# A change to a kernel

A Trainium2 kernel in Tile for eight cores. Each change is traced through the code before it is run; then its result is given, and at the end why.

## The inputs

From the reference program:

~~~python
D_MODEL = 1024
BATCH = 1
SEQ = 1024
DEPTH = 2
GRID_W = 64
N_MIXERS = 2
NA_HEADS = 16
NA_HEAD_DIM = D_MODEL // NA_HEADS
NA_KH = 8
NA_KW = 16
DA_HEADS = 8
DA_HEAD_DIM = D_MODEL // (2 * DA_HEADS)
Q_BLOCK = 128
T5_BUCKETS = 32
T5_MAX_DIST = 128
D_FF = 2816
CONV_WIDTH = 3
PLE_DIM = 256
N_NORMS = 5
N_A_LAYERS = (DEPTH + 1) // 2
N_B_LAYERS = DEPTH // 2
EPS = 1e-6
kernel_name = "hybrid_natten_diffattn_convglu_encoder"
_drawn_inputs = setup_float32
def setup_float32(seed: int = 0) -> dict:
    key = jax.random.key(0)
    ks = jax.random.split(key, 20)
    f32 = jnp.float32
    D, F = D_MODEL, D_FF
    nrm = lambda k, s: jax.random.normal(k, s, f32)
    return {
        'x': nrm(ks[0], (BATCH, SEQ, D)),
        'p': nrm(ks[1], (DEPTH, BATCH, SEQ, PLE_DIM)),
        'norm_g': 1.0 + 0.05 * nrm(ks[2], (DEPTH, N_NORMS, D)),
        'na_w_qkv': nrm(ks[3], (N_A_LAYERS, D, 3 * D)) * D ** -0.5,
        'na_rpb': 0.1 * nrm(ks[4], (N_A_LAYERS, NA_HEADS, 2 * NA_KH - 1, 2 * NA_KW - 1)),
        'na_w_o': nrm(ks[5], (N_A_LAYERS, D, D)) * D ** -0.5,
        'da_w_qkv': nrm(ks[6], (N_B_LAYERS, D, 3 * D)) * D ** -0.5,
        'da_lambda': 0.1 * nrm(ks[7], (N_B_LAYERS, 4, DA_HEAD_DIM)),
        'da_subln_g': 1.0 + 0.05 * nrm(ks[8], (N_B_LAYERS, 2 * DA_HEAD_DIM)),
        'da_w_o': nrm(ks[9], (N_B_LAYERS, D, D)) * D ** -0.5,
        't5_table': 0.1 * nrm(ks[10], (T5_BUCKETS, DA_HEADS)),
        'ffn_w_in': nrm(ks[11], (DEPTH, D, 2 * F)) * D ** -0.5,
        'ffn_conv_w': nrm(ks[12], (DEPTH, CONV_WIDTH, F)) * CONV_WIDTH ** -0.5,
        'ffn_conv_b': 0.02 * nrm(ks[13], (DEPTH, F)),
        'ffn_w_out': nrm(ks[14], (DEPTH, F, D)) * F ** -0.5,
        'ple_w_gate': nrm(ks[15], (DEPTH, D, D)) * D ** -0.5,
        'ple_w_proj': nrm(ks[16], (DEPTH, PLE_DIM, D)) * PLE_DIM ** -0.5,
    }
def setup_float32(seed=0):
    import zlib
    import numpy as np
    out = dict(_drawn_inputs(seed))
    spreads = {}
    factors = {'t5_table': 3.679, 'ffn_conv_b': 3.834}
    for name, (base, spread) in spreads.items():
        noise = np.random.default_rng([zlib.crc32(name.encode()), seed]).standard_normal(out[name].shape)
        drawn = base * np.exp(spread * noise) if base else spread * noise
        out[name] = __import__('jax').numpy.asarray(drawn.astype(out[name].dtype))
    for name, factor in factors.items():
        out[name] = (out[name] * factor).astype(out[name].dtype)
    return out
def setup_inputs():
    return {k: jnp.asarray(v).astype(jnp.bfloat16) for k, v in setup_float32(0).items()}
~~~

## The kernel

This version passes the check below. Parts that the changes do not touch are left out, as marked.

~~~python
from contextlib import ExitStack
import numpy as np
from concourse import bass, mybir
from concourse.libnrt import PhysicalAddress, get_dma_mask_from_physical
BF = mybir.dt.bfloat16
F32 = mybir.dt.float32
A = mybir.AluOpType
AF = mybir.ActivationFunctionType
GROUP = [list(range(8))]
D = 1024
NCH = 11
EPS = 1e-6
LAMBDA_INIT = 0.8 - 0.6 * float(np.exp(-0.3))
NEG = -1.0e30
T5_RUNS = [(-1023, 15), (-90, 14), (-63, 13), (-45, 12), (-31, 11), (-22, 10), (-15, 9), (-11, 8), (-7, 7),
           (-6, 6), (-5, 5), (-4, 4), (-3, 3), (-2, 2), (-1, 1), (0, 0), (1, 17), (2, 18), (3, 19), (4, 20),
           (5, 21), (6, 22), (7, 23), (8, 24), (12, 25), (16, 26), (23, 27), (32, 28), (46, 29), (64, 30), (91, 31)]
def input_shard_spec():
    c8 = ("core_a", "core_b", "hbm")
    return {
        "p": (None, None, c8, None),
        "na_rpb": (None, c8, None, None),
        "t5_table": (None, c8),
        "ffn_conv_w": (None, None, "hbm"),
        "ffn_conv_b": (None, "hbm"),
        "ffn_w_out": (None, "hbm", None),
    }
def _np_bf16(a):
    import ml_dtypes
    return np.asarray(a, dtype=np.float32).astype(ml_dtypes.bfloat16)
def _onehot():
    oh = np.zeros((32, 2048), np.float32)
    ends = [r for r, _ in T5_RUNS[1:]] + [1024]
    for (s, b), e in zip(T5_RUNS, ends):
        oh[b, s + 1023:e + 1023] = 1.0
    return oh
def _mask():
    qc = 63 - np.arange(64)
    cs = np.clip(qc - 8, 0, 48)
    kc = np.arange(64)
    ok = (kc[None] >= cs[:, None]) & (kc[None] < cs[:, None] + 16)
    m = np.where(ok, 0.0, NEG).astype(np.float32)
    return np.concatenate([m, m], 0)
def kernel(tc, ins, outs):
    nc = tc.nc
    pid = nc.partition_id()
# ... lines 47 to 49 left out
    x_d = ins["x"]
    identity_d = nc.inline_tensor(_np_bf16(np.eye(128)), name="c_ident")
# ... lines 52 to 54 left out
    rpb_s = nc.dram_tensor("rpb_s", [1, 1088], BF)
    t5_s = nc.dram_tensor("t5_s", [1, 2304], BF)
    with ExitStack() as es:
        cp = es.enter_context(tc.sbuf_pool(name="const", bufs=1))
# ... lines 59 to 63 left out
        xall = b16.tile([128, 8, 1024], BF, name="xall", tag="b16")
        wqkv0 = cp.tile([128, 8, 3, 128], BF, name="wqkv0")
        wqkv1 = cp.tile([128, 8, 3, 128], BF, name="wqkv1")
        ident = cp.tile([128, 128], BF, name="ident")
        flip = cp.tile([128, 128], BF, name="flip")
        mask = cp.tile([128, 64], BF, name="mask")
        prm = [cp.tile([128, 128], BF, name=f"prm{l}") for l in range(2)]
        zero = cp.tile([1, 96], BF, name="zero")
        neghalf = cp.tile([128, 8], F32, name="neghalf")
        def load_prm(l, eng):
            eng.dma_start(out=prm[l][88:128, :], in_=ins["norm_g"][l].rearrange("n (k p) -> (n k) p", p=128))
            eng.dma_start(out=prm[l][0:33, :], in_=ins["ffn_conv_w"][l].rearrange("t (j p) -> (t j) p", p=128))
            eng.dma_start(out=prm[l][33:44, :], in_=ins["ffn_conv_b"][l].rearrange("(j p) -> j p", p=128))
        def load_qkv(w, src, j):
            nc.sync.dma_start(out=w[:, :, j, :],
                              in_=src[0, :, bass.ds(pid * 128 + j * 1024, 128)].rearrange("(k p) c -> p k c", p=128))
        nc.gpsimd.memset(zero[:], 0.0)
        for l in range(2):
            nc.gpsimd.memset(prm[l][:], 0.0)
        nc.gpsimd.memset(neghalf[:], -0.5)
        for t in range(2):
            nc.sync.dma_start(out=xall[:, t, :], in_=x_d[0, t * 128:(t + 1) * 128, :])
        nc.scalar.dma_start(out=rpb_s[0, 64:994], in_=ins["na_rpb"][0].rearrange("h r c -> (h r c)"))
        nc.scalar.dma_start(out=rpb_s[:, 0:64], in_=zero[:, 0:64])
        nc.scalar.dma_start(out=rpb_s[:, 994:1088], in_=zero[:, 0:94])
        nc.scalar.dma_start(out=ident[:], in_=identity_d[:, :])
        load_qkv(wqkv0, ins["na_w_qkv"], 1)
        for t in range(2, 4):
            nc.sync.dma_start(out=xall[:, t, :], in_=x_d[0, t * 128:(t + 1) * 128, :])
        load_prm(0, nc.sync)
        load_qkv(wqkv0, ins["na_w_qkv"], 0)
        nc.sync.dma_start(out=mask[:], in_=mask_d[:, :])
        tg = [wk.tile([128, 468], BF, name=f"tg{h}", tag="wT") for h in range(2)]
        te = cp.tile([128, 2, 14, 64], BF, name="te", tag="te")
        ti = [cp.tile([128, 9, 64], BF, name=f"ti{h}") for h in range(2)]
        for h in range(2):
            for rho in range(2):
                src = bass.AP(tensor=rpb_s, offset=(h * 15 + 1 - rho) * 31 + 16, ap=[[1, 64], [1, 467]])
                nc.sync.dma_start(out=tg[h][(1 - rho) * 64:(2 - rho) * 64, 0:467], in_=src)
        load_qkv(wqkv0, ins["na_w_qkv"], 2)
        for t in range(4, 8):
            nc.sync.dma_start(out=xall[:, t, :], in_=x_d[0, t * 128:(t + 1) * 128, :])
        nc.sync.dma_start(out=flip[:], in_=flip_d[:, :])
        def make_table(h):
            a = tg[h][:, 0:64]
            win = bass.AP(tensor=a.tensor, offset=a.offset, ap=[list(a.ap[0]), [31, 14], [1, 64]])
            nc.gpsimd.tensor_tensor(out=te[:, h], in0=win,
                                    in1=mask[:].unsqueeze(1).to_broadcast([128, 14, 64]), op=A.add)
        def make_table2(h):
            nc.gpsimd.tensor_copy(ti[h][:], te[:, h, 2:11, :])
            nc.gpsimd.memset(ti[h][64:128, 8, :], NEG)
            nc.gpsimd.memset(ti[h][0:64, 0, :], NEG)
        xres = ap_.tile([128, 1024], BF, name="xres", tag="xres")
        gb = [[None, None], [None, None]]
        def load_gb(l):
            for i, n in enumerate((1, 3)):
                g = cp.tile([128, 1024], BF, name=f"gb{l}{i}", tag=f"gb{i}")
                nc.sync.dma_start(out=g[:], in_=ins["norm_g"][l, n:n + 1, :].to_broadcast([128, 1024]))
                gb[l][i] = g
        def load_big(src):
            ts = []
            for q in range(4):
                t = wp.tile([128, 2, 1024], BF, name="wff", tag="wff")
                nc.sync.dma_start(out=t[:], in_=src[256 * q:256 * (q + 1), :].rearrange("(k p) c -> p k c", p=128))
                ts.append(t)
            return ts
        def load_win(l, cols):
            t = wp.tile([128, 8, 256], BF, name="wff", tag="wff")
            at = 0
            for c0, n in cols:
                nc.sync.dma_start(out=t[:, :, at:at + n],
                                  in_=ins["ffn_w_in"][l, :, bass.ds(par * 1408 + c0, n)]
                                  .rearrange("(k p) c -> p k c", p=128))
                at += n
            return t
        def load_wout(l, g):
            n = 2 if g < 5 else 1
            t = wp.tile([128, 2, 1024], BF, name="wff", tag="wff")
            nc.sync.dma_start(out=t[:, 0:n, :], in_=ins["ffn_w_out"][l, 256 * g:256 * g + 128 * n, :]
                              .rearrange("(k p) c -> p k c", p=128))
            return t
        def load_tail1(l, wo_src):
            w = {}
            w["wo"] = load_big(wo_src)
            w["proj"] = wp.tile([128, 2, 1024], BF, name="wff", tag="wff")
            nc.sync.dma_start(out=w["proj"][:], in_=ins["ple_w_proj"][l].rearrange("(k p) c -> p k c", p=128))
            w["p"] = cp.tile([128, 256], BF, name=f"p{l}", tag="p")
            nc.sync.dma_start(out=w["p"][:], in_=ins["p"][l, 0])
            val, gate = {}, {}
            for kind, g in (("v", 0), ("v", 1), ("v", 2), ("g", 0), ("g", 1), ("v", 3), ("g", 2), ("v", 4), ("g", 3),
                            ("g", 4)):
                t = load_win(l, [((2816 if kind == "v" else 0) + 256 * g, 256)])
                for i in range(2):
                    (val if kind == "v" else gate)[2 * g + i] = t[:, :, i * 128:(i + 1) * 128]
            t = load_win(l, [(1280, 128), (2816 + 1280, 128)])
            gate[10], val[10] = t[:, :, 0:128], t[:, :, 128:256]
            w["val"], w["gate"] = val, gate
            return w
        def load_tail2(l, w):
            w["out"] = [load_wout(l, g) for g in range(6)]
            w["plegate"] = load_big(ins["ple_w_gate"][l])
        W0 = load_tail1(0, ins["na_w_o"][0])
        nc.sync.dma_start(out=xres[:], in_=x_d[0, bass.ds(pid * 128, 128), :])
        load_gb(0)
        for j in range(3):
            load_qkv(wqkv1, ins["da_w_qkv"], j)
        load_prm(1, nc.sync)
        t5 = cp.tile([128, 4], BF, name="t5")
        nc.gpsimd.memset(t5[:], 0.0)
        oh = cp.tile([128, 512], BF, name="oh")
        for q in range(4):
            nc.sync.dma_start(out=t5[32 * q:32 * q + 32, q:q + 1], in_=ins["t5_table"][:, :])
            nc.sync.dma_start(out=oh[32 * q:32 * q + 32, :], in_=onehot_d[:, 512 * q:512 * q + 512])
        lam = cp.tile([128, 4, 64], BF, name="lam")
        nc.sync.dma_start(out=lam[:], in_=ins["da_lambda"].rearrange("o a d -> o (a d)").to_broadcast([128, 256]))
        sg = cp.tile([128, 1], BF, name="sg")
        nc.sync.dma_start(out=sg[:], in_=ins["da_subln_g"].rearrange("o d -> d o"))
        S32 = 1.0 / 32.0
        def sq_act(src, acc, scale=S32):
            n = src.shape[-1]
            jk = wk.tile([128, 1024], BF, name="jkA", tag="jkA", bufs=1)
            nc.scalar.activation(jk[:, 0:n], src, AF.Square, scale=scale, accum_out=acc)
        def sq_dve(src, acc, scale, init):
            n = src.shape[-1]
            jk = ap_.tile([128, 1024], BF, name="jkD", tag="pp")
            nc.vector.tensor_tensor_reduce(out=jk[:, 0:n], in0=src, in1=src, scale=scale, scalar=init,
                                           op0=A.mult, op1=A.add, accum_out=acc)
        def pow_sum(a, b):
            w = a.shape[-1]
            s = st.tile([128, w], F32, name="psum_", tag=f"psum{w}")
            nc.gpsimd.tensor_tensor(out=s[:], in0=a, in1=b, op=A.add)
            r = st.tile([128, w], F32, name="prs", tag=f"prs{w}")
            nc.gpsimd.tensor_tensor(out=r[:], in0=s[:], in1=neghalf[:, 0:w], op=A.pow)
            return r
        def pow_eps(a, eps):
            w = a.shape[-1]
            s = st.tile([128, w], F32, name="psum_", tag=f"psum{w}")
            nc.gpsimd.tensor_scalar(out=s[:], in0=a, scalar1=eps, scalar2=None, op0=A.add)
            r = st.tile([128, w], F32, name="prs", tag=f"prs{w}")
            nc.gpsimd.tensor_tensor(out=r[:], in0=s[:], in1=neghalf[:, 0:w], op=A.pow)
            return r
        prmT = []
        def make_prm(l, pt):
            nc.tensor.transpose(pt[:, 0:128], prm[l][:], ident[:])
            t = cp.tile([128, 128], F32, name=f"prmT{l}")
            nc.vector.tensor_copy(t[:], pt[:, 0:128])
            prmT.append(t)
        def gcols(l, n, k, m=1):
            return prmT[l][:, 88 + n * 8 + k:88 + n * 8 + k + m]
        def hilo(r, w):
            hi = st.tile([128, w], BF, name="hi", tag=f"hi{w}")
            nc.vector.tensor_copy(hi[:], r)
            lo = st.tile([128, w], BF, name="lo", tag=f"lo{w}")
            nc.vector.tensor_tensor(out=lo[:], in0=r, in1=hi[:], op=A.subtract)
            return hi, lo
        def spread(dst, hi, lo, w):
            for t in range(w):
                for n, x in enumerate((hi, lo)):
                    nc.tensor.matmul(dst[:, t, :], lhsT=x[:, t:t + 1].to_broadcast([128, 128]), rhs=ident[:],
                                     start=(n == 0), stop=(n == 1))
        def rev(ap):
            return ap.rearrange("p (c j) -> p c j", j=128)[:, :, ::-1]
        def evac_q(dst, pq, rb):
            nc.vector.scalar_tensor_tensor(out=dst.rearrange("p (c j) -> p c j", j=128), in0=rev(pq), scalar=0.125,
                                           in1=rev(rb), op0=A.mult, op1=A.mult)
        QT = ap_.tile([128, 1024], BF, name="QT", tag="QT")
        KT = ap_.tile([128, 1024], BF, name="KT", tag="KT")
        V = ap_.tile([128, 8, 128], BF, name="V", tag="V")
        hT = b16.tile([128, 8, 1024], BF, name="hT", tag="b16")
        osend = ap_.tile([128, 8, 128], BF, name="osend0", tag="osend")
        class Nat:
            def __init__(self, c, tiles):
                self.c, self.tiles = c, tiles
                if c < 2:
                    self.r0, self.nr, self.joff = 0, 8, 6 - 2 * c
                elif c >= 6:
                    self.r0, self.nr, self.joff = 8, 8, 14 - 2 * c
                else:
                    self.r0, self.nr, self.joff = 2 * c - 4, 9, None
                self.nk, self.k0 = self.nr * 64, self.r0 * 64
                self.E, self.PT = [None, None], [None, None]
                self.sm = st.tile([128, 2], F32, name="sm", tag="sm2")
            def scores(self):
                c, nk, k0 = self.c, self.nk, self.k0
                self.S = [self.tiles("S") for _ in range(2)]
                for n0 in range(0, nk, 512):
                    n1 = min(nk, n0 + 512)
                    for h in range(2):
                        nc.tensor.matmul(self.S[h][:, n0:n1], lhsT=QT[h * 64:(h + 1) * 64, c * 128:(c + 1) * 128],
                                         rhs=KT[h * 64:(h + 1) * 64, k0 + n0:k0 + n1], start=True, stop=True)
            def soft(self, h):
                nk = self.nk
                bias = ti[h][:] if self.joff is None else te[:, h, self.joff:self.joff + 8, :]
                sb = wk.tile([128, 576], F32, name="sb", tag="sb1")
                nm = st.tile([128, 1], F32, name="nm", tag="nm")
                nc.vector.tensor_tensor_reduce(out=sb[:, 0:nk], in0=self.S[h][:, 0:nk],
                                               in1=bias.rearrange("p r c -> p (r c)"), scale=-1.0, scalar=3.0e38,
                                               op0=A.add, op1=A.min, accum_out=nm[:])
                E = wk.tile([128, 576], BF, name="E", tag="E", bufs=2)
                nc.scalar.activation(E[:, 0:nk], sb[:, 0:nk], AF.Exp, bias=nm[:], scale=-1.0,
                                     accum_out=self.sm[:, h:h + 1])
                self.E[h] = E
            def turn(self, h, cpy):
                nk, E = self.nk, self.E[h]
                pt = self.tiles("pt")
                PT = wk.tile([128, 5, 128], BF, name="PT", tag="PT")
# ... lines 270 to 278 left out
            def values(self):
# ... lines 280 to 282 left out
                for h in range(2):
                    PT = self.PT[h]
# ... lines 285 to 291 left out
                rr = st.tile([128, 2], F32, name="rr", tag="rr")
                nc.vector.reciprocal(out=rr[:], in_=self.sm[:])
                o = wk.tile([128, 128], BF, name="o", tag="o")
# ... lines 295 to 299 left out
        with tc.psum_pool(name="psA", bufs=2, reuse_waits="tile") as ps:
            def trt(name="tr"):
                return ps.tile([128, 512], BF, name=name, tag="tr", bufs=2)
            def ft(name="f"):
                return ps.tile([128, 512], F32, name=name, tag="f", bufs=6)
            def tilesA(kind):
                return trt() if kind == "pt" else ft()
            make_prm(0, trt())
            rs, pks = [], []
            def squares(half):
                ss = st.tile([128, 4], F32, name="ss", tag="ss4")
                return ss
            def evac(k, half, pt):
                dst = hT[:, k, half * 512:(half + 1) * 512]
                if k % 2 == 0:
                    nc.scalar.activation(dst, pt[:], AF.Copy, scale=gcols(0, 0, k))
                else:
                    nc.vector.tensor_scalar(out=dst, in0=pt[:], scalar1=gcols(0, 0, k), scalar2=None, op0=A.mult)
            def turn_x(half, ks):
                for k in ks:
                    pt = trt()
                    for t4 in range(4):
                        nc.tensor.transpose(pt[:, t4 * 128:(t4 + 1) * 128],
                                            xall[:, half * 4 + t4, k * 128:(k + 1) * 128], ident[:])
                    evac(k, half, pt)
            def proj(half, j):
                sl = slice(half * 512, (half + 1) * 512)
                p = ft()
                for k in range(8):
                    nc.tensor.matmul(p[:], lhsT=wqkv0[:, k, j, :], rhs=hT[:, k, sl], start=(k == 0), stop=(k == 7))
                return p
            def projv(half):
                pv = ft()
                for t4 in range(4):
                    t = half * 4 + t4
                    for k in range(8):
                        nc.tensor.matmul(pv[:, t4 * 128:(t4 + 1) * 128], lhsT=hT[:, k, t * 128:(t + 1) * 128],
                                         rhs=wqkv0[:, k, 2, :], start=(k == 0), stop=(k == 7))
                return pv
            def rnorm(half, ss):
                r = pow_eps(ss[:], EPS)
                hi, lo = hilo(r[:], 4)
                return r, hi, lo
            def spread_r(half, hi, lo):
                rb_p = ft()
                spread(rb_p[:].rearrange("p (t q) -> p t q", t=4), hi, lo, 4)
                rb = wk.tile([128, 512], F32, name="rb", tag="t2")
                nc.scalar.copy(rb[:], rb_p[:])
                return rb
            def evac_v(half, pv, r):
                for t4 in range(4):
                    nc.scalar.activation(V[:, half * 4 + t4, :], pv[:, t4 * 128:(t4 + 1) * 128], AF.Copy,
                                         scale=r[:, t4:t4 + 1])
            ss = st.tile([128, 4], F32, name="ss", tag="ss4")
            sq_act(xall[:, 0, :], ss[:, 0:1])
            sq_dve(xall[:, 1, :], ss[:, 1:2], 1.0 / D, 0.0)
            sq_act(xall[:, 2, :], ss[:, 2:3])
            turn_x(0, range(8))
            sq_dve(xall[:, 3, :], ss[:, 3:4], 1.0 / D, 0.0)
            r, hi, lo = rnorm(0, ss)
            make_table(0)
            make_table(1)
            pk = proj(0, 1)
            pq = proj(0, 0)
            rb = spread_r(0, hi, lo)
            nc.vector.tensor_tensor(out=KT[:, 0:512], in0=pk[:], in1=rb[:], op=A.mult)
            evac_q(QT[:, 0:512], pq[:], rb[:])
            pv = projv(0)
            evac_v(0, pv, r)
            ss = st.tile([128, 4], F32, name="ss", tag="ss4")
# ... lines 370 to 398 left out
        with tc.psum_pool(name="psB", bufs=2, reuse_waits="tile") as ps:
            def tilesB(kind):
                if kind == "S":
                    return ps.tile([128, 576], F32, name="S", tag="S")
                if kind == "pt":
                    return ps.tile([128, 640], BF, name="pt", tag="pt")
                return ps.tile([128, 256], F32, name="po", tag="po")
# ... lines 406 to 409 left out
            for c in range(3, 9):
# ... lines 411 to 420 left out
                cur = nxt
        def a2a(cc, sem, osend, orecv):
            inc = cc.remote_dma_broadcast_einops(orecv[:], osend[:], remote_sem=sem, rearrange="R p S f -> S p R f")
            cc.wait_inc(sem, inc, acquire=[orecv[:]])
        def swap(cc, sem, dst, src):
            for arm in tc.SwitchCoreId([mybir.EngineType.Pool], n=128):
                phys = arm.pa.phys
                pa = PhysicalAddress.from_phys(phys ^ 1)
                cc.remote_dma(dst, src, remote_sem=sem, pid=pa.pnc, routing_id=pa.rid,
                              dma_engine_mask=get_dma_mask_from_physical(phys, phys ^ 1))
            cc.wait_inc(sem, 16, acquire=[dst])
        def gather(cc, sem, dst, src):
            inc = cc.remote_dma_broadcast_einops(dst, src, remote_sem=sem, repeat="R p f -> S p R f")
            cc.wait_inc(sem, inc, acquire=[dst])
        def recv_bufs(l):
            b = {}
            b["o"] = ap_.tile([128, 8, 128], BF, name=f"orecv{l}", tag="orecv")
            b["h2"] = ap_.tile([128, 8, 130], BF, name=f"h2P{l}", tag="h2P")
            b["y"] = [ap_.tile([128, 512], BF, name=f"yr{l}{n}", tag=f"yr{n}") for n in range(2)]
            b["every"] = ap_.tile([128, 10, 16], BF, name=f"every{l}")
            nc.gpsimd.memset(b["every"][:], 0.0)
            return b, [b["o"][:], b["h2"][:], b["y"][0][:], b["y"][1][:], b["every"][:]]
        TT = cp.tile([128, 1920], BF, name="TT", tag="te")
        lamn = cp.tile([128, 1], F32, name="lamn")
        subg = cp.tile([128, 1], F32, name="subg")
        def layer1_prep(pt, y):
            make_prm(1, pt)
            brow = cp.tile([128, 4, 4], BF, name="brow")
# ... lines 449 to 454 left out
            sl_ = st.tile([128, 2], F32, name="sl", tag="sl")
            lj = wk.tile([128, 64], F32, name="lj", tag="lj", bufs=1)
# ... lines 457 to 459 left out
            el = st.tile([128, 2], F32, name="el", tag="el")
# ... lines 461 to 464 left out
        class Tail:
            def __init__(self, l, W, osend, res, cc, sems, B, ps):
                self.l, self.W, self.osend, self.res = l, W, osend, res
                self.cc, self.sems, self.B, self.ps = cc, sems, B, ps
            def a(self, name="a"):
                return self.ps.tile([128, 512], F32, name=name, tag="a", bufs=3)
            def b(self, name="b"):
                return self.ps.tile([128, 512], F32, name=name, tag="b", bufs=3)
            def tr(self, name="tr"):
                return self.ps.tile([128, 1024], BF, name=name, tag="tr", bufs=2)
            def ppart(self):
                W = self.W
                pT = wk.tile([128, 2, 128], BF, name="pT", tag="pT", bufs=1)
# ... lines 478 to 481 left out
                pp = ap_.tile([128, 1024], BF, name="pp", tag="pp")
# ... lines 483 to 486 left out
                        nc.tensor.matmul(y[:], lhsT=pT[:, k, :], rhs=W["proj"][:, k, n * 512:(n + 1) * 512],
                                         start=(k == 0), stop=(k == 1))
                    nc.scalar.activation(pp[:, n * 512:(n + 1) * 512], y[:], AF.Copy, scale=0.5)
            def norm_first(self, y, g):
                self.tmp = wk.tile([128, 1024], F32, name="tmp", tag="sb1")
                self.ss = st.tile([128, 2], F32, name="ssn", tag="ssn")
                sq_act(y[:], self.ss[:, 0:1])
                self.sse = st.tile([128, 1], F32, name="sse", tag="sse")
                nc.gpsimd.tensor_scalar(out=self.sse[:], in0=self.ss[:, 0:1], scalar1=EPS, scalar2=None, op0=A.add)
                nc.vector.tensor_tensor(out=self.tmp[:, 0:512], in0=y[:], in1=g[:, 0:512], op=A.mult)
            def norm_second(self, y, g):
                sq_act(y[:], self.ss[:, 1:2])
                nc.vector.tensor_tensor(out=self.tmp[:, 512:1024], in0=y[:], in1=g[:, 512:1024], op=A.mult)
                return pow_sum(self.sse[:], self.ss[:, 1:2])
            def add(self, outt, r, res, n):
                s = slice(n * 512, (n + 1) * 512)
                nc.vector.scalar_tensor_tensor(out=outt[:, s], in0=self.tmp[:, s], scalar=r[:], in1=res[:, s],
                                               op0=A.mult, op1=A.add)
            def project(self):
# ... lines 506 to 508 left out
                hO = ap_.tile([128, 8, 130], BF, name=f"h2O{l}", tag="h2O")
                nc.gpsimd.memset(hO[:, :, 0:1], 0.0)
                nc.gpsimd.memset(hO[:, :, 129:130], 0.0)
                x1 = ap_.tile([128, 1024], F32, name=f"x1{l}", tag=("xA", "xB")[l])
# ... lines 513 to 522 left out
                ss = st.tile([128, 2], F32, name="ssx", tag="ssx")
                sse = st.tile([128, 1], F32, name="sse", tag="sse")
# ... lines 525 to 530 left out
                h = wk.tile([128, 1024], BF, name="hn", tag="h", bufs=4)
                pts = [self.tr(), self.tr()]
                for n in range(2):
# ... lines 534 to 538 left out
                    self.evac4(pts[n], l, 2, n, lambda k, m: hO[:, k:k + m, 1:129])
            def evac4(self, pt, l, norm, n, dst):
                k = n * 4
                for i in range(2):
                    nc.scalar.activation(dst(k + i, 1), pt[:, i * 128:(i + 1) * 128].unsqueeze(1), AF.Copy,
                                         scale=gcols(l, norm, k + i))
                nc.vector.tensor_tensor(out=dst(k + 2, 2), in0=pt[:, 256:512].rearrange("p (k t) -> p k t", k=2),
                                        in1=gcols(l, norm, k + 2, 2).unsqueeze(2).to_broadcast([128, 2, 128]),
                                        op=A.mult)
            def share(self):
                l, hO, hP, every = self.l, self.hO, self.B["h2"], self.B["every"]
                edges = ap_.tile([128, 16], BF, name=f"edges{l}")
                ev = edges[:].rearrange("p (k e) -> p k e", e=2)
                swap(self.cc, self.sems[1], hP[:], hO[:])
                nc.vector.tensor_copy(ev[:, :, 0:1], hO[:, :, 1:2])
                nc.vector.tensor_copy(ev[:, :, 1:2], hO[:, :, 128:129])
                inc = self.cc.remote_dma_broadcast_einops(every[:, 1:9, :], edges[:], remote_sem=self.sems[2],
                                                          repeat="R p f -> S p R f")
                self.cc.wait_inc(self.sems[2], inc, acquire=[every[:]])
                evv = every[:].rearrange("p s (k e) -> p s k e", e=2)
                for h, c in ((hO, pid), (hP, mate)):
                    nc.vector.tensor_copy(h[:, :, 0:1],
                                          evv[:, bass.ds(c, 1), :, 1:2].rearrange("p s k e -> p (s k) e"))
                    nc.vector.tensor_copy(h[:, :, 129:130],
                                          evv[:, bass.ds(c + 2, 1), :, 0:1].rearrange("p s k e -> p (s k) e"))
            def ffn(self):
# ... lines 565 to 567 left out
                def do_val(g, sides):
                    if g not in vals:
                        vals[g] = self.a("pv")
                    v = vals[g][:].rearrange("p (i s t) -> p i s t", i=2, s=2)
                    for i in range(2 if g < 5 else 1):
                        for s in sides:
                            for k in range(8):
                                nc.tensor.matmul(v[:, i, s, :], lhsT=W["val"][2 * g + i][:, k, :],
                                                 rhs=(hO, hP)[s][:, k, 1:129], start=(k == 0), stop=(k == 7))
                gv = ap_.tile([128, NCH, 2, 128], BF, name="gv", tag="gv")
                P = prmT[l]
# ... lines 579 to 581 left out
                load_tail2(l, W)
                for g in range(6):
                    if g < 3:
                        do_val(g, (1,))
                    n = 2 if g < 5 else 1
                    t2 = wk.tile([128, 2, 2, 128], F32, name="t2", tag="t2")
                    for i in range(n):
# ... lines 589 to 592 left out
                                nc.tensor.matmul(pg[:, s, :], lhsT=W["gate"][j][:, k, :], rhs=(hO, hP)[s][:, k, :],
                                                 start=(k == 0), stop=(k == 7))
                        t0 = wk.tile([128, 2, 128], F32, name="t0", tag="t0")
                        nc.scalar.activation(t0[:], pg[:, :, 1:129], AF.Identity, scale=P[:, 11 + j:12 + j],
                                             bias=P[:, 33 + j:34 + j])
                        t1 = wk.tile([128, 2, 128], F32, name="t1", tag="t1")
# ... lines 599 to 602 left out
                    ge = wk.tile([128, 2, 2, 128], BF, name="ge", tag="ge")
# ... lines 604 to 608 left out
                def wout(py, s, n, stop):
                    for j in range(NCH):
                        nc.tensor.matmul(py[:], lhsT=gv[:, j, s, :],
                                         rhs=W["out"][j // 2][:, j % 2, n * 512:(n + 1) * 512],
                                         start=(j == 0), stop=(stop and j == NCH - 1))
                xh = ap_.tile([128, 1024], F32, name=f"xh{l}", tag="xC")
                nc.vector.tensor_tensor(out=xh[:], in0=x1[:], in1=self.pp[:], op=A.add)
                ys = [ap_.tile([128, 512], BF, name=f"ys{l}{n}", tag=f"ys{n}") for n in range(2)]
# ... lines 617 to 629 left out
                xb = wk.tile([128, 1024], BF, name="xb", tag="h", bufs=4)
                h4T = ap_.tile([128, 8, 128], BF, name=f"h4T{l}", tag="hkT")
                x2p = ap_.tile([128, 1024], F32, name=f"x2{l}", tag=("xB", "xA")[l])
                pts = [self.tr(), self.tr()]
                ss = st.tile([128, 2], F32, name="ssx", tag="ssx")
                sse = st.tile([128, 1], F32, name="sse", tag="sse")
# ... lines 636 to 649 left out
            def ple(self, q, h4T, r4, x2p, dst):
                s = slice(q * 256, (q + 1) * 256)
                y = self.b("yg")
                for k in range(8):
                    nc.tensor.matmul(y[:, 0:256], lhsT=h4T[:, k, :], rhs=self.W["plegate"][k // 2][:, k % 2, s],
                                     start=(k == 0), stop=(k == 7))
                th = wk.tile([128, 256], BF, name="th", tag="t0")
                nc.scalar.activation(th[:], y[:, 0:256], AF.Tanh, scale=r4[:])
                u = wk.tile([128, 256], BF, name="u", tag="t1")
                nc.vector.tensor_tensor(out=u[:], in0=th[:], in1=self.pp[:, s], op=A.mult)
                nc.vector.tensor_tensor(out=dst, in0=u[:], in1=x2p[:, s], op=A.add)
                return u
        osend1 = ap_.tile([128, 8, 128], BF, name="osend1", tag="osend")
        QT1 = ap_.tile([128, 1024], BF, name="QT1", tag="QT")
        KT1 = ap_.tile([128, 1024], BF, name="KT1", tag="KT")
        V1 = ap_.tile([128, 8, 128], BF, name="V1", tag="V")
        h1T = ap_.tile([128, 8, 128], BF, name="h1T")
        B0, sh0 = recv_bufs(0)
        with tc.psum_pool(name="psT0", bufs=1, reuse_waits="tile") as ps:
            with tc.collective(replica_groups=GROUP, shared_outs=sh0, sems=5) as cc:
                T = Tail(0, W0, osend, xres, cc, cc.sems, B0, ps)
# ... lines 671 to 674 left out
            xg = b16.tile([128, 4, 8, 256], BF, name="xg", tag="b16")
            fin = b16.tile([128, 4, 8, 256], BF, name="fin", tag="b16")
            rg3 = ap_.tile([128, 8, 1], F32, name="rg")
# ... lines 678 to 681 left out
            xb3 = wk.tile([128, 1024], BF, name="xb3", tag="h", bufs=4)
            x3 = ap_.tile([128, 1024], F32, name="x30", tag="xA")
            ss4 = st.tile([128, 4], F32, name="ssq", tag="ss4")
# ... lines 685 to 698 left out
            st1 = st.tile([128, 1], F32, name="st1", tag="st1")
            nc.vector.tensor_reduce(out=st1[:], in_=ss4[:], axis=mybir.AxisListType.X, op=A.add)
            rown = pow_eps(st1[:], EPS)
            gather(cc, cc.sems[4], rg3[:], rown[:])
            W1 = load_tail1(1, ins["da_w_o"][0])
            load_gb(1)
            pq = [T.a("pq") for _ in range(2)]
            pk = [T.b("pk") for _ in range(2)]
            pv = [T.a("pv0"), T.b("pv1")]
            for q in range(4):
# ... lines 709 to 715 left out
                if q == 3:
                    hi, lo = hilo(rg, 8)
                    rb1 = wk.tile([128, 1024], F32, name="rb1", tag="sb1")
                    for half in range(2):
                        rbp = T.ps.tile([128, 512], F32, name="rbp", tag="tr", bufs=2)
# ... lines 721 to 736 left out
        with tc.psum_pool(name="psI", bufs=1, reuse_waits="tile") as ps:
            class Dif:
                def __init__(self, i):
                    self.i = i
                    self.E, self.dg, self.sm = [None, None], [None, None], [None, None]
                def scores(self):
                    i = self.i
                    self.S = [ps.tile([128, 1024], F32, name="S", tag="S", bufs=2) for _ in range(2)]
                    for n in range(2):
                        for m in range(2):
                            nc.tensor.matmul(self.S[m][:, n * 512:(n + 1) * 512],
                                             lhsT=QT1[m * 64:(m + 1) * 64, i * 128:(i + 1) * 128],
                                             rhs=KT1[m * 64:(m + 1) * 64, n * 512:(n + 1) * 512], start=True,
                                             stop=True)
                def mx(self, m):
                    i = self.i
                    self.sb = wk.tile([128, 1024], F32, name="sb1", tag="sb1")
                    self.nm = st.tile([128, 1], F32, name="nm", tag="nm")
                    nc.vector.tensor_tensor_reduce(out=self.sb[:], in0=self.S[m][:],
                                                   in1=TT[:, 896 - 128 * i:1920 - 128 * i], scale=-1.0, scalar=3.0e38,
                                                   op0=A.add, op1=A.min, accum_out=self.nm[:])
                def exp(self, m):
                    e = wk.tile([128, 1024], BF, name="e", tag="h", bufs=4)
                    sm = st.tile([128, 1], F32, name="sm", tag="sm")
                    nc.scalar.activation(e[:], self.sb[:], AF.Exp, bias=self.nm[:], scale=-1.0, accum_out=sm[:])
                    self.E[m], self.sm[m] = e, sm
                def diag(self, m):
                    r = st.tile([128, 1], F32, name="r", tag="r")
                    nc.vector.reciprocal(out=r[:], in_=self.sm[m][:])
                    d = wk.tile([128, 128], BF, name="d", tag="d", bufs=4)
                    if m == 0:
                        nc.gpsimd.tensor_scalar(out=d[:], in0=flip[:], scalar1=r[:], scalar2=None, op0=A.mult)
                    else:
                        nc.gpsimd.tensor_scalar(out=d[:], in0=flip[:], scalar1=r[:], scalar2=lamn[:], op0=A.mult,
                                                op1=A.mult)
                    self.dg[m] = d
                def combine(self):
                    pw = ps.tile([128, 8, 128], F32, name="pw", tag="pw")
                    for j in range(8):
                        for m in range(2):
                            nc.tensor.matmul(pw[:, j, :], lhsT=self.E[m][:, j * 128:(j + 1) * 128],
                                             rhs=self.dg[m][:], start=(m == 0), stop=(m == 1))
                    self.wT = wk.tile([128, 8, 128], BF, name="wT", tag="wT")
                    nc.scalar.copy(self.wT[:], pw[:])
                def values(self):
                    self.po = ps.tile([128, 128], F32, name="po", tag="po")
                    for j in range(8):
                        nc.tensor.matmul(self.po[:], lhsT=self.wT[:, j, :], rhs=V1[:, j, :], start=(j == 0),
                                         stop=(j == 7))
                    ss = st.tile([128, 1], F32, name="sso", tag="sso")
                    sq_act(self.po[:], ss[:], float(128 ** -0.5))
                    self.r = pow_eps(ss[:], EPS)
                def send(self):
                    o = wk.tile([128, 128], BF, name="o", tag="o")
                    nc.vector.tensor_scalar(out=o[:], in0=self.po[:], scalar1=self.r[:], scalar2=None, op0=A.mult)
                    pot = ps.tile([128, 128], BF, name="pot", tag="pot")
                    nc.tensor.transpose(pot[:], o[:], ident[:])
                    nc.vector.tensor_scalar(out=osend1[:, self.i, :], in0=pot[:], scalar1=subg[:], scalar2=None,
                                            op0=A.mult)
# ... lines 796 to 813 left out
        with tc.psum_pool(name="psT1", bufs=1, reuse_waits="tile") as ps:
            T = Tail(1, W1, osend1, x3, cc, cc.sems[5:10], B1, ps)
            T.project()
            h4T, r4, x2p = T.ffn()
            xf = ap_.tile([128, 1024], BF, name="xf", tag="xres")
            for q in range(4):
                s = slice(q * 256, (q + 1) * 256)
                T.ple(q, h4T, r4, x2p, xf[:, s])
                gather(cc, cc.sems[10 + q], fin[:, q], xf[:, s])
                nc.sync.dma_start(out=out[0].rearrange("(r p) f -> p r f", p=128)[:, :, s], in_=fin[:, q])
            es_cc.close()
~~~

## The check

Each version is built for the chip and then run in the instruction-level simulator with its race detector on. The run must end, and the outputs must be finite and agree with the reference within bounds. A version can fail by a data race, a semaphore race, a deadlock, NaN or inf, wrong values, a read of memory that it has not written, or a refusal by the build. The simulator fills memory that was never written with NaN and refuses most reads of bytes that still belong to an earlier tile. Tile gives a tile its slot at its first write; tiles of one tag take their slots in the order in which the code first writes them, while other ready work may be reordered; a deadlock over slots is found when the kernel is built.

## Change 1, to the kernel above

~~~diff
--- before.py
+++ after.py
@@ -1,7 +1,7 @@
 from contextlib import ExitStack
 import numpy as np
 from concourse import bass, mybir
-from concourse.libnrt import PhysicalAddress, get_dma_mask_from_physical
+from concourse.libnrt import PhysicalAddress, get_dma_mask_from_physical, logical_to_physical_core_id
 BF = mybir.dt.bfloat16
 F32 = mybir.dt.float32
 A = mybir.AluOpType
@@ -68,7 +68,6 @@
         flip = cp.tile([128, 128], BF, name="flip")
         mask = cp.tile([128, 64], BF, name="mask")
         prm = [cp.tile([128, 128], BF, name=f"prm{l}") for l in range(2)]
-        zero = cp.tile([1, 96], BF, name="zero")
         neghalf = cp.tile([128, 8], F32, name="neghalf")
         def load_prm(l, eng):
             eng.dma_start(out=prm[l][88:128, :], in_=ins["norm_g"][l].rearrange("n (k p) -> (n k) p", p=128))
@@ -77,21 +76,21 @@
         def load_qkv(w, src, j):
             nc.sync.dma_start(out=w[:, :, j, :],
                               in_=src[0, :, bass.ds(pid * 128 + j * 1024, 128)].rearrange("(k p) c -> p k c", p=128))
-        nc.gpsimd.memset(zero[:], 0.0)
+        wz = cp.tile([128, 128], BF, name="wz")
+        nc.vector.memset(wz[:], 0.0)
         for l in range(2):
             nc.gpsimd.memset(prm[l][:], 0.0)
         nc.gpsimd.memset(neghalf[:], -0.5)
-        for t in range(2):
+        for t in range(4):
             nc.sync.dma_start(out=xall[:, t, :], in_=x_d[0, t * 128:(t + 1) * 128, :])
+        nc.scalar.dma_start(out=ident[:], in_=identity_d[:, :])
+        load_prm(0, nc.scalar)
+        load_qkv(wqkv0, ins["na_w_qkv"], 1)
         nc.scalar.dma_start(out=rpb_s[0, 64:994], in_=ins["na_rpb"][0].rearrange("h r c -> (h r c)"))
-        nc.scalar.dma_start(out=rpb_s[:, 0:64], in_=zero[:, 0:64])
-        nc.scalar.dma_start(out=rpb_s[:, 994:1088], in_=zero[:, 0:94])
-        nc.scalar.dma_start(out=ident[:], in_=identity_d[:, :])
-        load_qkv(wqkv0, ins["na_w_qkv"], 1)
-        for t in range(2, 4):
-            nc.sync.dma_start(out=xall[:, t, :], in_=x_d[0, t * 128:(t + 1) * 128, :])
-        load_prm(0, nc.sync)
+        nc.gpsimd.dma_start(out=rpb_s[:, 0:64], in_=wz[0:1, 0:64])
+        nc.gpsimd.dma_start(out=rpb_s[:, 994:1088], in_=wz[0:1, 0:94])
         load_qkv(wqkv0, ins["na_w_qkv"], 0)
+        load_qkv(wqkv0, ins["na_w_qkv"], 2)
         nc.sync.dma_start(out=mask[:], in_=mask_d[:, :])
         tg = [wk.tile([128, 468], BF, name=f"tg{h}", tag="wT") for h in range(2)]
         te = cp.tile([128, 2, 14, 64], BF, name="te", tag="te")
@@ -100,7 +99,6 @@
             for rho in range(2):
                 src = bass.AP(tensor=rpb_s, offset=(h * 15 + 1 - rho) * 31 + 16, ap=[[1, 64], [1, 467]])
                 nc.sync.dma_start(out=tg[h][(1 - rho) * 64:(2 - rho) * 64, 0:467], in_=src)
-        load_qkv(wqkv0, ins["na_w_qkv"], 2)
         for t in range(4, 8):
             nc.sync.dma_start(out=xall[:, t, :], in_=x_d[0, t * 128:(t + 1) * 128, :])
         nc.sync.dma_start(out=flip[:], in_=flip_d[:, :])
@@ -120,15 +118,17 @@
                 g = cp.tile([128, 1024], BF, name=f"gb{l}{i}", tag=f"gb{i}")
                 nc.sync.dma_start(out=g[:], in_=ins["norm_g"][l, n:n + 1, :].to_broadcast([128, 1024]))
                 gb[l][i] = g
-        def load_big(src):
+        def load_big(src, after=None):
             ts = []
             for q in range(4):
                 t = wp.tile([128, 2, 1024], BF, name="wff", tag="wff")
+                hold(t, after)
                 nc.sync.dma_start(out=t[:], in_=src[256 * q:256 * (q + 1), :].rearrange("(k p) c -> p k c", p=128))
                 ts.append(t)
             return ts
-        def load_win(l, cols):
+        def load_win(l, cols, after=None):
             t = wp.tile([128, 8, 256], BF, name="wff", tag="wff")
+            hold(t, after)
             at = 0
             for c0, n in cols:
                 nc.sync.dma_start(out=t[:, :, at:at + n],
@@ -136,33 +136,39 @@
                                   .rearrange("(k p) c -> p k c", p=128))
                 at += n
             return t
-        def load_wout(l, g):
+        def load_wout(l, g, after=None):
             n = 2 if g < 5 else 1
             t = wp.tile([128, 2, 1024], BF, name="wff", tag="wff")
+            hold(t, after)
             nc.sync.dma_start(out=t[:, 0:n, :], in_=ins["ffn_w_out"][l, 256 * g:256 * g + 128 * n, :]
                               .rearrange("(k p) c -> p k c", p=128))
             return t
+        ORDER = (("v", 0), ("v", 1), ("v", 2), ("g", 0), ("g", 1), ("v", 3), ("g", 2), ("v", 4), ("g", 3), ("g", 4))
         def load_tail1(l, wo_src):
-            w = {}
+            w = {"val": {}, "gate": {}}
             w["wo"] = load_big(wo_src)
             w["proj"] = wp.tile([128, 2, 1024], BF, name="wff", tag="wff")
             nc.sync.dma_start(out=w["proj"][:], in_=ins["ple_w_proj"][l].rearrange("(k p) c -> p k c", p=128))
             w["p"] = cp.tile([128, 256], BF, name=f"p{l}", tag="p")
             nc.sync.dma_start(out=w["p"][:], in_=ins["p"][l, 0])
-            val, gate = {}, {}
-            for kind, g in (("v", 0), ("v", 1), ("v", 2), ("g", 0), ("g", 1), ("v", 3), ("g", 2), ("v", 4), ("g", 3),
-                            ("g", 4)):
-                t = load_win(l, [((2816 if kind == "v" else 0) + 256 * g, 256)])
+            return w
+        def load_in(l, w, lo, hi, after=None):
+            for kind, g in (ORDER + (("x", 5),))[lo:hi]:
+                if kind == "x":
+                    t = load_win(l, [(1280, 128), (2816 + 1280, 128)], after)
+                    w["gate"][10], w["val"][10] = t[:, :, 0:128], t[:, :, 128:256]
+                    continue
+                t = load_win(l, [((2816 if kind == "v" else 0) + 256 * g, 256)], after)
                 for i in range(2):
-                    (val if kind == "v" else gate)[2 * g + i] = t[:, :, i * 128:(i + 1) * 128]
-            t = load_win(l, [(1280, 128), (2816 + 1280, 128)])
-            gate[10], val[10] = t[:, :, 0:128], t[:, :, 128:256]
-            w["val"], w["gate"] = val, gate
-            return w
-        def load_tail2(l, w):
-            w["out"] = [load_wout(l, g) for g in range(6)]
+                    w["val" if kind == "v" else "gate"][2 * g + i] = t[:, :, i * 128:(i + 1) * 128]
+        def hold(t, after):
+            if after is not None:
+                nc.gpsimd.tensor_copy(t[0:1, 0, 0:1], after)
+        def load_tail2(l, w, after):
+            w["out"] = [load_wout(l, g, after) for g in range(6)]
             w["plegate"] = load_big(ins["ple_w_gate"][l])
         W0 = load_tail1(0, ins["na_w_o"][0])
+        load_in(0, W0, 0, 11)
         nc.sync.dma_start(out=xres[:], in_=x_d[0, bass.ds(pid * 128, 128), :])
         load_gb(0)
         for j in range(3):
@@ -231,6 +237,10 @@
         V = ap_.tile([128, 8, 128], BF, name="V", tag="V")
         hT = b16.tile([128, 8, 1024], BF, name="hT", tag="b16")
         osend = ap_.tile([128, 8, 128], BF, name="osend0", tag="osend")
+        def warm(p, n):
+            for _ in range(n):
+                tc.keep_in_program_order(nc.tensor.matmul(p[:, 0:512], lhsT=wz[:], rhs=wz[:].unsqueeze(1).to_broadcast([128, 4, 128]), start=True,
+                                                          stop=True))
         class Nat:
             def __init__(self, c, tiles):
                 self.c, self.tiles = c, tiles
@@ -304,6 +314,7 @@
                 return ps.tile([128, 512], F32, name=name, tag="f", bufs=6)
             def tilesA(kind):
                 return trt() if kind == "pt" else ft()
+            warm(ft(), 8)
             make_prm(0, trt())
             rs, pks = [], []
             def squares(half):
@@ -356,10 +367,10 @@
             sq_act(xall[:, 2, :], ss[:, 2:3])
             turn_x(0, range(8))
             sq_dve(xall[:, 3, :], ss[:, 3:4], 1.0 / D, 0.0)
+            pk = proj(0, 1)
             r, hi, lo = rnorm(0, ss)
             make_table(0)
             make_table(1)
-            pk = proj(0, 1)
             pq = proj(0, 0)
             rb = spread_r(0, hi, lo)
             nc.vector.tensor_tensor(out=KT[:, 0:512], in0=pk[:], in1=rb[:], op=A.mult)
@@ -432,6 +443,19 @@
         def gather(cc, sem, dst, src):
             inc = cc.remote_dma_broadcast_einops(dst, src, remote_sem=sem, repeat="R p f -> S p R f")
             cc.wait_inc(sem, inc, acquire=[dst])
+        def to_rank0(cc, sem, dst, src):
+            for arm in tc.SwitchCoreId([mybir.EngineType.Pool], n=256):
+                rank = arm.logical % 8
+                phys = arm.pa.phys
+                to = logical_to_physical_core_id(arm.logical - rank, arm.node_id_4, trn_type="TRN2")
+                pa = PhysicalAddress.from_phys(to)
+                cc.remote_dma(dst(rank), src, remote_sem=sem, pid=pa.pnc, routing_id=pa.rid,
+                              dma_engine_mask=get_dma_mask_from_physical(phys, to))
+                if rank == 0:
+                    n = sum(bin(get_dma_mask_from_physical(logical_to_physical_core_id(arm.logical + r, arm.node_id_4,
+                                                                                       trn_type="TRN2"), to)).count("1")
+                            for r in range(8))
+                    cc.wait_inc(sem, n, acquire=[dst(r) for r in range(8)])
         def recv_bufs(l):
             b = {}
             b["o"] = ap_.tile([128, 8, 128], BF, name=f"orecv{l}", tag="orecv")
@@ -579,7 +603,10 @@
                 for g in range(3):
                     do_val(g, (0,))
                 self.share()
-                load_tail2(l, W)
+                load_tail2(l, W, hP[0:1, 0, 1:2])
+                if l == 0:
+                    W1.update(load_tail1(1, ins["da_w_o"][0]))
+                    load_in(1, W1, 0, 3)
                 for g in range(6):
                     if g < 3:
                         do_val(g, (1,))
@@ -664,6 +691,7 @@
         KT1 = ap_.tile([128, 1024], BF, name="KT1", tag="KT")
         V1 = ap_.tile([128, 8, 128], BF, name="V1", tag="V")
         h1T = ap_.tile([128, 8, 128], BF, name="h1T")
+        W1 = {}
         B0, sh0 = recv_bufs(0)
         with tc.psum_pool(name="psT0", bufs=1, reuse_waits="tile") as ps:
             with tc.collective(replica_groups=GROUP, shared_outs=sh0, sems=5) as cc:
@@ -700,7 +728,7 @@
             nc.vector.tensor_reduce(out=st1[:], in_=ss4[:], axis=mybir.AxisListType.X, op=A.add)
             rown = pow_eps(st1[:], EPS)
             gather(cc, cc.sems[4], rg3[:], rown[:])
-            W1 = load_tail1(1, ins["da_w_o"][0])
+            load_in(1, W1, 3, 11, rg[0:1, 0:1])
             load_gb(1)
             pq = [T.a("pq") for _ in range(2)]
             pk = [T.b("pk") for _ in range(2)]
@@ -819,6 +847,7 @@
             for q in range(4):
                 s = slice(q * 256, (q + 1) * 256)
                 T.ple(q, h4T, r4, x2p, xf[:, s])
-                gather(cc, cc.sems[10 + q], fin[:, q], xf[:, s])
-                nc.sync.dma_start(out=out[0].rearrange("(r p) f -> p r f", p=128)[:, :, s], in_=fin[:, q])
+                to_rank0(cc, cc.sems[10 + q], lambda r, q=q: fin[:, q, r, :], xf[:, s])
+                with tc.If(pid == 0):
+                    nc.sync.dma_start(out=out[0].rearrange("(r p) f -> p r f", p=128)[:, :, s], in_=fin[:, q])
             es_cc.close()
~~~

### Trace

1. The hunks in order.
   - Import `logical_to_physical_core_id`.
   - `zero` goes. `wz` [128,128] BF is memset on VectorE.
   - Startup DMAs are reordered: `load_prm(0)` moves to the scalar queue, the `rpb_s` edges to the gpsimd queue.
   - `load_big`, `load_win` and `load_wout` gain `hold`, a GpSimd one-element copy into the new `wff` tile.
   - `load_tail1` is split; `load_in` takes slices of 11 entries.
   - `warm` adds 8 matmuls into one `f` bank.
   - `proj(0, 1)` moves ahead of `rnorm`.
   - `to_rank0` replaces the last gather, on `sems[10+q]` and `fin`.
   - In `ffn`, `load_tail2` gets `hP[0:1, 0, 1:2]`, and layer 0 starts W1's loads.
   - `W1 = {}` comes early; `load_in(1, W1, 3, 11, rg[0:1, 0:1])` comes later.
   - The `out` DMA goes under `tc.If(pid == 0)`.

2. Are the `rpb_s` edges still zero before use? `wz` is written by `nc.vector.memset(wz[:], 0.0)` before the two gpsimd DMAs. They cover 0:64 (64 elements) and 994:1088 (94). With 64:994 (930 = 2·15·31) all 1088 are written. The `tg` reads come later in code on the sync queue and reach at most offset (15+1)·31+16 = 512, plus 63+466 = 1041. That is below 1088, and Tile orders the RAW on `rpb_s` across queues. Printed uses of `zero` are all removed.

3. `load_prm(0, nc.scalar)` writes rows 88:128, 0:33 and 33:44 after the GpSimd memset of the whole `prm[0]`. The WAW crosses from Pool to a DMA, and semaphores are generated for it. `make_prm` reads later. `wqkv0` index 2 is loaded earlier than before and nothing reads it sooner.

4. `warm(ft(), 8)`: `lhsT` is [128,128] and `rhs` is [128,4,128] by a zero-step broadcast, 512 columns. Output is 512 fp32 = 2 KiB, one bank. All eight are start=True, stop=True on zeros, so they only overwrite. Operands are SBUF bf16 with K=128. Output is 2-D against a 3-D moving operand of equal element count; whether the builder compares ranks is not shown by any printed line. The tile is never read, so its release depends on the matmuls alone. Pool psA: 2 `tr` + 6 `f` = 8 banks, unchanged; the next tiles `pk`, `pq`, `rb_p`, `pv` make five `f` tiles with the warm one. No later matmul inherits bits, since every group, or the first one in its bank, begins with start.

5. Moving `pk = proj(0, 1)`: it reads `hT[:, k, 0:512]`, written by `evac(k, 0, pt)` inside `turn_x(0, range(8))`, which precedes it. `wqkv0[:, k, 1, :]` is loaded. Neither needs `r`, so the move changes only priority.

6. Does `hold` exist when called? `load_big` names it as a closure; `def hold` stands before `W0 = load_tail1(...)`, the first call. With `after=None` it does nothing. With `after`, `t[0:1, 0, 0:1]` is [1,1] in SBUF, as is `hP[0:1, 0, 1:2]`; GpSimd may touch both. The DMA then overwrites that element (WAW, tracked), including `load_wout` g=5 where n=1 covers index 0.

7. Is `hP` valid there? `swap(...)` in `share` acquires `hP[:]`, and `share` stands before `load_tail2`. Columns 1:129 come from the swap itself. The read comes before layer 1's `recv_bufs` in the code, so the slot's reuse waits for it.

8. Does `load_in` still fill the same keys? `ORDER + (("x", 5),)` has 11 entries. W0 takes 0..11. W1 takes 0..3 (v0, v1, v2), then 3..11 (g0, g1, v3, g2, v4, g3, g4, x5). Val keys: 0-9 and 10; gate keys: 0-9 and 10. `W1.update(...)` places empty dicts in the same object, then both calls fill them; `Tail(1, W1, ...)` gets that object. `W1 = {}` precedes the Tail that uses it.

9. Can the `wff` order deadlock? First-write order is tail1 16 tiles, `out` 6, `plegate` 4, W1's wo 4 + proj 1 + 3, then 8: 42, the same sequence as before. The bufs count is left out. Taking 16 as a trial: `out5` (22nd) needs the 6th, v0, released by `do_val(0, (1,))`, which needs only `hP`. W1's v2 (34th) needs the 18th, `out1`, released by `wout`, which does not depend on W1. x5 (42nd) needs the 26th, the last `plegate`, read by layer 0's `ple`, earlier in code. New is that GpSimd, not only sync, now waits for slots. At 16 the release of a hold's slot needs no later Pool work. At fewer slots, x5 could wait on W1's `wo`, but other ready Pool work may go ahead. The `p` tag: `p1` waits for `ppart` of layer 0, whose result `self.pp` is used in `xh` of the same `ffn`; the call itself is in unseen lines.

10. Is `rg` defined at `load_in(1, W1, 3, 11, ...)`? `hilo(rg, 8)` shows a 2-D operand of 8 columns, and `rg3` is [128,8,1]; the binding lies in left-out lines. The copy follows `gather(... rg3[:] ...)`, whose wait acquires the bytes. The fp32 to bf16 copy on Pool is an ordinary cast.

11. `to_rank0`: core r sends `xf[:, s]` [128,256] to `fin[:, q, r, :]`, also [128,256], on rank 0. The eight slices are disjoint. The wait on rank 0 counts popcounts of mask(r → rank 0) for r = 0..7, the same mask that each sender passes with the same arguments. Does one transfer add one per engine in its mask? The Trainium skill's DMA page says each participating engine posts +1, and that SWDGE posts from all 16; `swap` waits 16 with its pair mask. If a narrower mask still added 16, n would be short and rank 0 could read before the data landed. The printed lines do not fix a remote mask's increment; the computed sum is consistent with per-engine counting.

12. Can different increments meet that wait? The wait asks for the sum of all eight, one semaphore per q (10..13), so no subset suffices. Other ranks neither wait nor receive. `acquire` covers all eight slices in rank 0's arm, and the `out` DMA of `fin[:, q]` runs only where `pid == 0`, following in code. The readiness of rank 0's `fin` rests on the collective's shared outputs, left out.

13. Output on cores 1 to 7 is no longer written. The old kernel wrote an identical full copy from every core; whether the check reads only core 0 is not printed. The deliberate pairing of rank 0's receive and write leaves the one copy complete: 4 column blocks of 256 × 8 ranks.

14. Weighing: no certain fault follows from the printed lines. The riskiest new access is the sync read of `fin[:, q]` on rank 0, closed by `cc.wait_inc(sem, n, acquire=[dst(r) for r in range(8)])`. Remaining doubts are the increment per mask, the wait placed in one arm, and unwritten outputs on other cores. A pass is the likelier forecast.

Verdict before the run: it passes the check (chance of passing: 60 in 100).

### Result

The version passed the check.

## Why change 1 passed

A near version read memory that it had not written, or went out of bounds:

~~~text
concourse.bass_interp.WorkerFailure: Worker process crashed during simulation: 2 (exit code 1), 3 (exit code 1), 4 (exit code 1)
Worker 2 raised RuntimeError: Attempt to read data for sbuf tensor fin_2037 (id: 275) accessed memory that's potentially conflicting with
- hT_227 (line 238, id: 48)
(The other workers' errors are in this exception's `raised`, and on stderr.)
~~~

From that version to this one:

~~~diff
--- before.py
+++ after.py
@@ -849,4 +849,5 @@
                 T.ple(q, h4T, r4, x2p, xf[:, s])
                 to_rank0(cc, cc.sems[10 + q], lambda r, q=q: fin[:, q, r, :], xf[:, s])
-                nc.sync.dma_start(out=out[0].rearrange("(r p) f -> p r f", p=128)[:, :, s], in_=fin[:, q])
+                with tc.If(pid == 0):
+                    nc.sync.dma_start(out=out[0].rearrange("(r p) f -> p r f", p=128)[:, :, s], in_=fin[:, q])
             es_cc.close()
~~~

The place where the near version broke is the final write of `out`. In `to_rank0` each core sends its `xf[:, s]` only to rank 0, into `dst(rank)`, that is `fin[:, q, rank, :]`. On the seven other cores nothing writes `fin`.

The line that keeps this right is `with tc.If(pid == 0):` before the `dma_start` that reads `fin[:, q]`. The near version lacked it, so every core read its own `fin`. Its message, from worker 2, says that the read of `fin_2037` touches memory potentially conflicting with `hT_227`. Both tiles carry the tag `b16`, and where `fin` received no data the bytes still count as the earlier tile's. Workers 3 and 4 crashed too; the message does not print their errors.

On rank 0 the read is safe through `cc.wait_inc(sem, n, acquire=[dst(r) for r in range(8)])`. `wait_inc` holds no engine here. It makes this core's later accesses to the acquired buffers wait, and where arms announce different totals a dependent after the join waits for the largest, and the join pads the other arms up to it. So the announcement inside `if rank == 0:` reaches the DMA after the arms.

The deciding rule, that most reads of bytes still belonging to an earlier tile are refused, comes from the check's own terms, and the message shows this read refused.

On a chip. No chip run of this version is shown, and a pass in the simulator leaves that open.

The trace in hindsight. Steps 12 and 13 decided it: no other rank receives, and the `out` DMA runs only under `pid == 0`. They did not join the two: without the `If`, the other cores read a `fin` that nobody filled. Step 14 credits only `wait_inc`, which protects rank 0 alone.

Recounted: 42 `wff` tiles up to the end of W1's `load_in`, offset 1041 below 1088, 11 entries in `load_in`. Step 9 leaves out the ten tiles that layer 1's `load_tail2` adds after those (6 `out`, 4 `plegate`), which makes 52 in all.

The pass settles, for the simulator, step 4's rank doubt, step 11's increment per mask, step 13's outputs of cores 1 to 7, and step 14's wait in one arm, which the padding at the join covers.

Step 9's 16 slots were a guess; step 7's order against layer 1's `recv_bufs`, step 9's `ppart` and step 10's `rg` rested on left-out lines.

To carry over. When a gather to all cores becomes a send to one core, check that every read of the receive buffer is confined to that core, since elsewhere the tile is never written unless the kernel writes it there itself, and its slot may still belong to an earlier tile.
